# A change to a kernel

A Trainium2 kernel in Tile. Each change is traced through the code before it is run; then its result is given, and at the end why.

## The inputs

From the reference program:

~~~python
D_MODEL = 2048
BATCH = 1
SEQ = 256
DEPTH = 1
GRID_W = 64
CTX_LEN = 256
MIX_WIDTH = D_MODEL
RWKV_WIDTH = D_MODEL // 2
RWKV_HEAD = 64
RWKV_HEADS = RWKV_WIDTH // RWKV_HEAD
W_LORA = 64
A_LORA = 64
G_LORA = 128
GMLP_WIDTH = MIX_WIDTH - RWKV_WIDTH
GMLP_GROUPS = 16
GMLP_GROUP = GMLP_WIDTH // GMLP_GROUPS
CHUNK = 128
D_FF = 5632
N_MOD = 9
RWKV_IN = 3 * RWKV_WIDTH + W_LORA + A_LORA + G_LORA
IN_WIDTH = RWKV_IN + 2 * GMLP_WIDTH
RWKV_SPLITS = (RWKV_WIDTH, 2 * RWKV_WIDTH, 3 * RWKV_WIDTH,
               3 * RWKV_WIDTH + W_LORA, 3 * RWKV_WIDTH + W_LORA + A_LORA)
ALPHA = (2.0 * DEPTH) ** 0.25
BETA = (8.0 * DEPTH) ** -0.25
LN_EPS = 1e-5
GN_EPS = 64e-5
kernel_name = "hymba_rwkv7_gmlp_macaron_deepnorm_dit"
_first_inputs = setup_inputs
_narrow_inputs = setup_inputs
~~~

The reference program's inputs, by name, type and shape:

~~~text
x: float32 [1, 256, 2048]
c: float32 [1, 2048]
ctx: float32 [1, 256, 2048]
c_ctx: float32 [2048]
w_ada: float32 [1, 2048, 18432]
b_ada: float32 [1, 18432]
ln_g: float32 [1, 3, 2048]
ln_b: float32 [1, 3, 2048]
ffn_a_wi: float32 [1, 2048, 11264]
ffn_a_wo: float32 [1, 5632, 2048]
ffn_b_wi: float32 [1, 2048, 11264]
ffn_b_wo: float32 [1, 5632, 2048]
w_in: float32 [1, 2048, 5376]
mu_shift: float32 [1, 3328]
w0: float32 [1, 2, 1024]
w_up: float32 [1, 2, 64, 1024]
a0: float32 [1, 2, 1024]
a_up: float32 [1, 2, 64, 1024]
g_up: float32 [1, 128, 1024]
k_k: float32 [1, 1024]
k_a: float32 [1, 1024]
r_k: float32 [1, 16, 64]
gn_g: float32 [1, 1024]
gn_b: float32 [1, 1024]
gm_ln_g: float32 [1, 1024]
gm_ln_b: float32 [1, 1024]
gm_ws: float32 [1, 16, 128, 128]
gm_bs: float32 [1, 16, 128]
w_out: float32 [1, 2048, 2048]
~~~

## The kernel

This version passes the check below. Parts that the changes do not touch are left out, as marked.

~~~python
import math
from contextlib import ExitStack
import concourse.bass as bass
import concourse.tile as tile
from concourse import mybir
from concourse.masks import make_identity
from concourse._compat import with_exitstack
F32 = mybir.dt.float32
F32R = mybir.dt.float32r
I32 = mybir.dt.int32
AF = mybir.ActivationFunctionType
ALU = mybir.AluOpType
AX = mybir.AxisListType
P = 128
D = 2048
KT = D // P
T = 256
W2 = 2 * T
DFF = 5632
NF = DFF // P
G = 4
RW = 1024
NRT = RW // P
L = 64
NCH = W2 // L
ALPHA = 2.0 ** 0.25
KAPPA = math.exp(-0.5)
LN_EPS = 1e-5
GN_EPS = 64e-5
def fl(ap):
    names = " ".join(f"a{i}" for i in range(len(ap.shape) - 1))
    return ap.rearrange(f"p {names} -> p ({names})")
def c64(ap):
    return ap.rearrange("p (c t) -> p c t", t=L)
@with_exitstack
def tile_layer(ctx: ExitStack, tc: tile.TileContext, x, c, ctx_in, c_ctx, w_ada, b_ada, ln_g, ln_b,
# ... lines 37 to 39 left out
    const = ctx.enter_context(tc.tile_pool(name="const", bufs=1))
    hp = ctx.enter_context(tc.tile_pool(name="hp", bufs=1))
    wp = ctx.enter_context(tc.tile_pool(name="wp", bufs=3))
    sp = ctx.enter_context(tc.tile_pool(name="sp", bufs=1))
    dr = ctx.enter_context(tc.tile_pool(name="dr", bufs=2, space=bass.MemoryType.DRAM))
    psum = ctx.enter_context(tc.tile_pool(name="psum", bufs=1, space=bass.MemoryType.PSUM))
    def ps_g(name):
        return psum.tile([P, 512], F32, tag="g", name=name, bufs=2)
    def ps_s(name):
        return psum.tile([P, 512], F32, tag="s", name=name, bufs=3)
    def ps_v(name):
        return psum.tile([P, 512], F32, tag="v", name=name, bufs=3)
    def held(name, shape=(P, 512), dt=F32):
        return sp.tile(list(shape), dt, tag="held", name=name, bufs=18)
    def tmp(name, shape=(P, 512), dt=F32):
        return sp.tile(list(shape), dt, tag="tmp", name=name, bufs=12)
    def sol(name, shape=(P, 512), dt=F32):
        return sp.tile(list(shape), dt, tag="sol", name=name, bufs=8)
    def own(name, shape=(P, 512), dt=F32, bufs=1):
        return sp.tile(list(shape), dt, tag=name, name=name, bufs=bufs)
    ident = const.tile([P, P], F32, name="ident")
    make_identity(nc, ident)
    ones = const.tile([P, P], F32, name="ones")
    nc.vector.memset(ones, 1.0 / D)
    bones = const.tile([P, P], F32, name="bones")
    nc.vector.memset(bones, 0.0)
    bmean = const.tile([P, P], F32, name="bmean")
# ... lines 67 to 70 left out
    i2 = const.tile([P, 64], F32, name="i2")
    for h in range(2):
        nc.vector.tensor_copy(i2[64 * h:64 * h + 64, :], ident[64 * h:64 * h + 64, 64 * h:64 * h + 64])
    m65 = const.tile([P, NCH, L + 1], F32, name="m65")
    nc.vector.memset(m65, 1.0)
    nc.vector.memset(m65[:, :, 0:1], 0.0)
    eps_ln = const.tile([P, 1], F32, name="eps_ln")
    nc.vector.memset(eps_ln, LN_EPS)
    eps_gn = const.tile([P, 1], F32, name="eps_gn")
    nc.vector.memset(eps_gn, GN_EPS)
    it = const.tile([P, 1], I32, name="it")
    nc.gpsimd.iota(it, pattern=[[0, 1]], base=0, channel_multiplier=1)
    bit0, bit1 = {}, {}
    for b in (1, 2, 16, 32):
        bi = const.tile([P, 1], I32, name=f"bi{b}")
        nc.vector.tensor_scalar(bi, it, b, None, op0=ALU.bitwise_and)
        b1 = const.tile([P, 1], F32, name=f"bit1_{b}")
        nc.vector.tensor_copy(b1, bi)
        nc.vector.tensor_scalar(b1, b1, 1.0 / b, None, op0=ALU.mult)
        b0 = const.tile([P, 1], F32, name=f"bit0_{b}")
        nc.vector.tensor_scalar(b0, b1, -1.0, 1.0, op0=ALU.mult, op1=ALU.add)
        bit0[b], bit1[b] = b0, b1
    ma, ml = [], []
    for d in range(2):
        sg = 1 if d == 0 else -1
        m = const.tile([P, 2, L], F32, name=f"ma{d}")
# ... lines 97 to 104 left out
        for l in (16, 32):
            m = const.tile([P, L], F32, name=f"ml{d}_{l}")
# ... lines 107 to 115 left out
    def rows_of(ap):
        f = ap.rearrange(" ".join(f"a{i}" for i in range(len(ap.shape))) + " -> (" +
                         " ".join(f"a{i}" for i in range(len(ap.shape))) + ")") if len(ap.shape) > 1 else ap
        return f.rearrange("(n p) -> n p", p=P)
# ... lines 120 to 124 left out
    col = {}
    for i in (1, 0, 2):
# ... lines 127 to 129 left out
        for nm, ap, r0, nr in pk:
            nc.sync.dma_start(raw[n:n + nr, :], rows_of(ap)[r0:r0 + nr, :])
            n += nr
        pt = ps_s("ptp")
        nc.tensor.transpose(pt[:, 0:n], raw[0:n, :], ident[0:n, 0:n])
        ct = const.tile([P, P], F32, name=f"pcol{i}")
        nc.vector.tensor_copy(ct[:, 0:n], pt[:, 0:n])
        n = 0
        for nm, ap, r0, nr in pk:
# ... lines 139 to 144 left out
    modc = const.tile([P, 9, 2, KT], F32, name="modc")
    ada_v = w_ada.rearrange("o d n -> (o d) n")
    def bias_col(m):
        return col["b0"][:, 16 * m:16 * m + 16] if m < 8 else col["b1"]
    def ada(m):
        pa = ps_s("pa")
        for kt in range(KT):
            for hf in range(2):
                raw = wp.tile([P, 1024], F32, tag="raw", name="raw", bufs=RAWB)
# ... lines 154 to 161 left out
        pt = ps_s("pat")
# ... lines 163 to 172 left out
    RAWB, HIB = 3, 2
    def wsplit(src):
        _, a, b = src.shape
        raw = wp.tile([P, a, b], F32, tag="raw", name="raw", bufs=RAWB)
        nc.sync.dma_start(raw, src)
        hi = wp.tile([P, a, b], F32R, tag="whi", name="whi", bufs=HIB)
        nc.scalar.copy(hi, raw)
        lo = wp.tile([P, a, b], F32R, tag="wlo", name="wlo", bufs=HIB)
        nc.vector.tensor_tensor(lo, raw, hi.bitcast(F32), op=ALU.subtract)
        return hi, lo
    def asplit(src, hi, lo):
        nc.scalar.copy(hi, src)
        nc.vector.tensor_tensor(lo, src, hi.bitcast(F32), op=ALU.subtract)
    def mm3(o, wh, wl, ah, al, start, stop):
        nc.tensor.matmul(o, wh, ah, start=start, stop=False)
        nc.tensor.matmul(o, wh, al, start=False, stop=False)
        nc.tensor.matmul(o, wl, ah, start=False, stop=stop)
    X = [held(f"X{d}") for d in range(KT)]
    hhi = [None] * KT
    hlo = [None] * KT
    def hset(d, src, n):
        hhi[d] = hp.tile([P, n], F32R, tag=f"hhi{d}", name=f"hhi{d}")
        hlo[d] = hp.tile([P, n], F32R, tag=f"hlo{d}", name=f"hlo{d}")
        asplit(src, hhi[d], hlo[d])
# ... lines 197 to 277 left out
        pv = ps_s("pv")
        nc.tensor.matmul(pv[:, 0:n], ones, acc, start=True, stop=True)
        return rsqrt(pv[:, 0:n], eps_ln, n)
    def rsqrt(var, eps, n):
        ve = tmp("ve")[:, 0:n]
        nc.vector.tensor_scalar(ve, var, eps, None, op0=ALU.add)
        sd = tmp("sd")[:, 0:n]
        nc.scalar.activation(sd, ve, AF.Sqrt)
        r = tmp("rs")[:, 0:n]
        nc.vector.reciprocal(r, sd)
        nc.vector.tensor_tensor(ve, ve, r, op=ALU.mult)
        nc.vector.tensor_tensor(ve, ve, r, op=ALU.mult)
        nc.vector.tensor_scalar(ve, ve, -0.5, 1.5, op0=ALU.mult, op1=ALU.add)
        nc.vector.tensor_tensor(r, r, ve, op=ALU.mult)
        return r
    def ln_cols(i, ms, mt, vs):
        g, b = col["lg"][:, 16 * i:16 * i + 16], col["lb"][:, 16 * i:16 * i + 16]
        mc = const.tile([P, 2, 2, KT], F32, name=f"mc{i}")
        for v in vs:
            nc.vector.tensor_tensor(mc[:, v, 0], g, modc[:, ms, v], op=ALU.mult)
            nc.vector.tensor_tensor(mc[:, v, 1], b, modc[:, ms, v], op=ALU.mult)
            nc.vector.tensor_tensor(mc[:, v, 1], mc[:, v, 1], modc[:, mt, v], op=ALU.add)
        ag = const.tile([P, 2, KT], F32, name=f"ag{i}")
        nc.vector.tensor_scalar(ag[:, 0], g, ALPHA, None, op0=ALU.mult)
        nc.vector.tensor_scalar(ag[:, 1], b, ALPHA, None, op0=ALU.mult)
        return mc, ag
    ffn(ffn_a_wi, ffn_a_wo, W2,
        [(slice(0, T), modc[:, 2, 0]), (slice(T, W2), modc[:, 2, 1])],
        {1: lambda: ada(2), 6: lambda: ada(3), 10: lambda: ada(4), 14: lambda: ada(5),
         18: lambda: ada(6), 22: lambda: ada(7), 26: lambda: ada(8)})
    mu = col["mu"]
    omu = const.tile([P, 26], F32, name="omu")
    nc.vector.tensor_scalar(omu, mu, -1.0, 1.0, op0=ALU.mult, op1=ALU.add)
    mus = const.tile([P, 6, 26], F32, name="mus")
    nc.vector.tensor_scalar(mus[:, 0], mu, bit0[1], None, op0=ALU.mult)
    nc.vector.tensor_scalar(mus[:, 1], mu, bit1[1], None, op0=ALU.mult)
    for i in range(4):
        nc.vector.tensor_scalar(mus[:, 2 + i], mus[:, i % 2], bit1[2] if i >= 2 else bit0[2], None, op0=ALU.mult)
    rstd = ln_stats(W2)
    mc, ag = ln_cols(0, 4, 3, (0, 1))
    xscr = dr.tile([KT, P, T], F32, name="xscr", bufs=1)
    oscr = dr.tile([NRT, P, T], F32, name="oscr", bufs=1)
    for d in range(KT):
        nc.vector.tensor_tensor(X[d], X[d], rstd, op=ALU.mult)
        hm = tmp("hm")
        for v in range(2):
            nc.scalar.activation(hm[:, T * v:T * v + T], X[d][:, T * v:T * v + T], AF.Identity,
                                 scale=mc[:, v, 0, d:d + 1], bias=mc[:, v, 1, d:d + 1])
        hset(d, hm, W2)
        x1 = tmp("x1", (P, T))
        nc.gpsimd.tensor_scalar(x1, X[d][:, T:W2], ag[:, 0, d:d + 1], ag[:, 1, d:d + 1], op0=ALU.mult, op1=ALU.add)
        nc.sync.dma_start(xscr[d], x1)
    winv = w_in.rearrange("o (k p) f -> p (o k) f", p=P)
    def gemm(colbase, n, pt):
        for hf in range(2):
            wh, wl = wsplit(winv[:, 8 * hf:8 * hf + 8, colbase:colbase + P])
            for kk in range(8):
                k = 8 * hf + kk
                mm3(pt[:, 0:n], wh[:, kk, :], wl[:, kk, :], hhi[k][:, W2 - n:], hlo[k][:, W2 - n:], k == 0, k == KT - 1)
    def shifted(pt, n, j, dst):
        nc.scalar.activation(dst[:, 0:n], pt[:, 0:n], AF.Identity, scale=omu[:, j:j + 1])
        def add(o, i, m):
            nc.vector.scalar_tensor_tensor(o, i, mus[:, m, j:j + 1], o, op0=ALU.mult, op1=ALU.add)
        if n == W2:
            add(dst[:, 1:T], pt[:, 0:T - 1], 0)
            add(dst[:, 0:T - 1], pt[:, 1:T], 1)
        xd, xs = dst[:, n - T:n], pt[:, n - T:n]
        rd, rs = xd.rearrange("p (r w) -> p r w", w=64), xs.rearrange("p (r w) -> p r w", w=64)
        add(rd[:, :, 1:64], rs[:, :, 0:63], 2)
        add(rd[:, :, 0:63], rs[:, :, 1:64], 3)
        add(xd[:, 64:T], xs[:, 0:T - 64], 4)
        add(xd[:, 0:T - 64], xs[:, 64:T], 5)
    wa = own("wa")
    pt = ps_g("pwa")
    gemm(3 * RW, W2, pt)
    shifted(pt, W2, 24, wa)
    nc.scalar.activation(wa[0:64, :], wa[0:64, :], AF.Tanh)
    gl = const.tile([P, T], F32, name="gl")
    pt = ps_g("pgl")
    gemm(3 * RW + P, T, pt)
    shifted(pt, T, 25, gl)
    nc.scalar.activation(gl, gl, AF.Sigmoid)
    rp = const.tile([64, 16, 16], F32, name="rp")
# ... lines 361 to 363 left out
    t16 = [const.tile([P, 8, L], F32, name=f"t16_{d}") for d in range(2)]
    for z in t16:
        nc.gpsimd.memset(z, 0.0)
    def prep(t, d, k, r, kk, ups, kdx):
        w0c, a0c = col["w0"][:, 8 * d + t:8 * d + t + 1], col["a0"][:, 8 * d + t:8 * d + t + 1]
        zp = tmp("zp", (P, NCH, L + 1))
        pz = ps_s("pz")
        nc.tensor.matmul(pz, ups[0:64, d, :], wa[0:64, :], start=True, stop=True)
        nc.scalar.activation(zp[:, :, 1:L + 1], c64(pz), AF.Sigmoid, bias=w0c)
        pa = ps_s("pa")
        nc.tensor.matmul(pa, ups[64:128, d, :], wa[64:128, :], start=True, stop=True)
        ic = tmp("ic")
        nc.scalar.activation(ic, pa, AF.Sigmoid, bias=a0c)
        nc.vector.tensor_reduce(zp[:, :, 0], zp[:, :, 1:L // 2 + 1], axis=AX.X, op=ALU.add, negate=True)
        pf = tmp("pf", (P, NCH, L + 1))
        nc.vector.tensor_tensor_scan(fl(pf), fl(m65), fl(zp), 0.0, op0=ALU.mult, op1=ALU.add)
        sgn = -KAPPA if d == 0 else KAPPA
        e = tmp("e", (P, NCH, L + 1))
        nc.scalar.activation(fl(e), fl(pf), AF.Exp, scale=sgn)
        ei = tmp("ei", (P, NCH, L + 1))
        nc.scalar.activation(fl(ei), fl(pf), AF.Exp, scale=-sgn)
        eprev, ecur = (e[:, :, 0:L], e[:, :, 1:L + 1]) if d == 0 else (e[:, :, 1:L + 1], e[:, :, 0:L])
        first, last = (0, L) if d == 0 else (L, 0)
        wn = own("wn", (P, NCH), bufs=3)
        if d == 0:
            nc.vector.tensor_tensor(wn[:, 0:7], e[:, 0:7, last], ei[:, 1:8, first], op=ALU.mult)
        else:
            nc.vector.tensor_tensor(wn[:, 1:8], e[:, 1:8, last], ei[:, 0:7, first], op=ALU.mult)
            nc.vector.tensor_tensor(wn[:, 0:1], e[:, 0:1, last], ei[:, 7:8, first], op=ALU.mult)
        ei = ei[:, :, 1:L + 1] if d == 0 else ei[:, :, 0:L]
        kd = tmp("kd")
        nc.vector.tensor_scalar(kd, ic, -1.0, col["ka"][:, t:t + 1], op0=ALU.add, op1=ALU.mult)
        nc.vector.scalar_tensor_tensor(kd, kd, 1.0, k, op0=ALU.add, op1=ALU.mult)
        if d == 0:
            nc.gpsimd.tensor_copy(kdx, kd[:, T:W2])
        else:
            nc.gpsimd.tensor_tensor(kdx, kdx, kd[:, T:W2], op=ALU.add)
        kt = tmp("kt")
        nc.gpsimd.tensor_tensor(c64(kt), c64(kd), ei, op=ALU.mult)
        nb = tmp("nb")
        nc.gpsimd.tensor_tensor(nb, kk, ic, op=ALU.mult)
        nc.vector.scalar_tensor_tensor(c64(nb), c64(nb), -1.0, ei, op0=ALU.mult, op1=ALU.mult)
        ac = tmp("ac", (P, 4, L))
        nc.gpsimd.tensor_tensor(ac, c64(kk)[:, 0:4], eprev[:, 0:4], op=ALU.mult)
        ar = held("ar", (P, 2, 4, L))
        nc.gpsimd.tensor_tensor(ar[:, 0], c64(kk)[:, 4:8], eprev[:, 4:8], op=ALU.mult)
        nc.vector.tensor_tensor(ar[:, 1], c64(r), ecur[:, 4:8], op=ALU.mult)
        amc = held("amc", (P, 2, 2, 2, L))
        amx = [held(f"amx{h}", (P, 2, 2, 2, L)) for h in range(2)]
        for h in range(2):
            hs = slice(64 * h, 64 * h + 64)
            for half in range(2):
                px = ps_s("px")
                w = L * (1 + half)
                for g in range(2):
                    for q in range(2):
                        cc = 2 * g + q
                        rhs = ar[hs, :, cc, :] if half else ac[hs, cc, :]
                        for m, lh in enumerate((nb, kt)):
                            o = (2 * g + m) * w
                            s0 = L * (4 * half + cc)
                            nc.tensor.matmul(px[64 * q:64 * q + 64, o:o + w], lh[hs, s0:s0 + L], rhs, start=True, stop=True)
                if half:
                    nc.vector.tensor_tensor(amx[h].rearrange("p g m a t -> p (g m) (a t)"),
                                            px.rearrange("p (x t) -> p x t", t=2 * L),
                                            fl(ma[d]).unsqueeze(1).to_broadcast([P, 4, 2 * L]), op=ALU.mult)
                else:
                    nc.vector.tensor_tensor(amc[:, h].rearrange("p g m t -> p (g m) t"),
                                            px[:, 0:256].rearrange("p (x t) -> p x t", t=L),
                                            ma[d][:, 0:1, :].to_broadcast([P, 4, L]), op=ALU.mult)
        rhs = [held(f"rhs{i}", (P, 2, 2, 2, 64)) for i in range(2)]
        nbt = held("nbt", (P, 4, P))
        ktt = held("ktt", (P, 4, P))
        pt = ps_s("pt")
        for g in range(4):
            src = (ac if g < 2 else ar[:, 0])[:, 2 * (g % 2):2 * (g % 2) + 2]
            nc.tensor.transpose(pt[:, P * g:P * g + P], fl(src), ident)
        for i in range(2):
            nc.scalar.copy(rhs[i][:, :, :, 1, :], pt[:, 256 * i:256 * i + 256].rearrange("p (g h c) -> p g h c", g=2, h=2))
        for src, dst in ((nb, nbt), (kt, ktt)):
            pt = ps_s("pt")
            for g in range(4):
                nc.tensor.transpose(pt[:, P * g:P * g + P], src[:, P * g:P * g + P], ident)
            nc.scalar.copy(fl(dst), pt)
        return dict(wn=wn, ar=ar, amc=amc, amx=amx, rhs=rhs, nbt=nbt, ktt=ktt)
    def small_inverse(d, s):
        a1 = tmp("a1", (P, 2, 4, L))
        for h in range(2):
            if d == 0:
                nc.gpsimd.tensor_copy(a1[:, h, 0:2, :], s["amc"][:, h, :, 0, :])
                nc.gpsimd.tensor_copy(a1[:, h, 2:4, :], s["amx"][h][:, :, 0, 0, :])
            else:
                nc.vector.transpose(a1[:, h, 0:2, :], s["amc"][:, h, :, 0, :])
                nc.vector.transpose(a1[:, h, 2:4, :], s["amx"][h][:, :, 0, 0, :])
        scr = dr.tile([P, 8, L], F32, tag="scr", name="scr")
        nc.sync.dma_start(scr, a1.rearrange("p h g t -> p (h g) t"))
        gat = own("gat", (64, 16, 16))
        for i in range(8):
            b = i % 4
            nc.sync.dma_start(gat[8 * i:8 * i + 8], scr[16 * i:16 * i + 16, :, 16 * b:16 * b + 16].rearrange("s j t -> j s t"))
        sub = own("sub", (64, 16, 16))
        for i in range(1, 16):
            nc.vector.tensor_tensor(sub[:, 0:i, 0:i], rp[:, 0:i, 0:i],
                                    gat[:, 0:i, i].unsqueeze(1).to_broadcast([64, i, i]), op=ALU.mult)
            nc.vector.tensor_reduce(rp[:, 0:i, i], sub[:, 0:i, 0:i], axis=AX.X, op=ALU.add)
        scr2 = dr.tile([64, 16, 16], F32, tag="scr2", name="scr2")
        nc.sync.dma_start(scr2, rp)
        for i in range(8):
            b = i % 4
            nc.sync.dma_start(t16[d][16 * i:16 * i + 16, :, 16 * b:16 * b + 16],
                              scr2[8 * i:8 * i + 8].rearrange("j s t -> s j t"))
    def solve(d, s, vt, y):
        amc, amx, ar, rhs, nbt, ktt, wn = (s[n] for n in ("amc", "amx", "ar", "rhs", "nbt", "ktt", "wn"))
        def a1(h, g):
            return amc[:, h, g, 0, :] if g < 2 else amx[h][:, g - 2, 0, 0, :]
        def aak(h, g):
            return amc[:, h, g, 1, :] if g < 2 else amx[h][:, g - 2, 1, 0, :]
        oth = sol("oth", (P, 8, L))
        nc.vector.transpose(oth, t16[d])
        R, Dn = (t16[d], oth) if d == 0 else (oth, t16[d])
        for l in (16, 32):
            pX = ps_v("pX")
            for i in range(8):
                for q in range(2):
                    qs = slice(64 * q, 64 * q + 64)
                    nc.tensor.matmul(pX[qs, L * i:L * i + L], a1(i // 4, i % 4)[qs], Dn[qs, i, :], start=True, stop=True)
            Xl = sol("Xl", (P, 8, L))
            nc.vector.tensor_tensor(Xl, pX.rearrange("p (i t) -> p i t", t=L),
                                    ml[d][l].unsqueeze(1).to_broadcast([P, 8, L]), op=ALU.mult)
            pR = ps_v("pR")
            for i in range(8):
                for q in range(2):
                    qs = slice(64 * q, 64 * q + 64)
                    nc.tensor.matmul(pR[qs, L * i:L * i + L], Xl[qs, i, :], R[qs, i, :], start=True, stop=True)
            Rn = sol("Rn", (P, 8, L))
            nc.vector.tensor_tensor(fl(Rn), pR, fl(R), op=ALU.add)
            R = Rn
            if l == 16:
                Dn = sol("Dn", (P, 8, L))
                nc.vector.transpose(Dn, R)
        pv = ps_v("pav")
        for i in range(8):
            h, g = i // 4, i % 4
            j = 2 * g + h
            for q in range(2):
                qs = slice(64 * q, 64 * q + 64)
                nc.tensor.matmul(pv[qs, 64 * j:64 * j + 64], aak(h, g)[qs], vt[qs, g, 64 * h:64 * h + 64], start=True, stop=True)
        for i in range(2):
            nc.scalar.copy(rhs[i][:, :, :, 0, :], pv[:, 256 * i:256 * i + 256].rearrange("p (g h c) -> p g h c", g=2, h=2))
        upt = []
        for half in range(2):
            pu = ps_v("pu")
            for g in range(2):
                for h in range(2):
                    o = (g * 2 + h) * 128
                    for q in range(2):
                        qs = slice(64 * q, 64 * q + 64)
                        nc.tensor.matmul(pu[qs, o:o + 128], R[qs, 4 * h + 2 * half + g, :],
                                         rhs[half][qs, g, h].rearrange("p a c -> p (a c)"), start=True, stop=True)
            u = sol("upt", (P, 2, 2, 2, 64))
            nc.scalar.copy(fl(u), pu)
            upt.append(u)
        gi = sol("gi", (P, 4, 2, 64))
        wc = sol("wc", (P, 4, 2, 64))
        qy = sol("qy", (P, 2, 2, 2, L))
        qt, yl = qy[:, 0], qy[:, 1]
        order = list(range(8)) if d == 0 else [3, 2, 1, 0, 7, 6, 5, 4]
        end = order[-1]
        w4 = wn.rearrange("p (g q) -> p g q", q=2)
        arx = ar[:, 1].rearrange("p (g q) t -> p g q t", q=2)
        yv = y.rearrange("p (g q t) -> p g q t", g=2, q=2)
        for q in range(2):
            qs = slice(64 * q, 64 * q + 64)
            pg = ps_v("pg")
            for g in range(4):
                u = upt[g // 2]
                for h in range(2):
                    hs = slice(64 * h, 64 * h + 64)
                    o = g * 128
                    nc.tensor.matmul(pg[hs, o:o + 64], u[qs, g % 2, h, 1, :], nbt[qs, g, hs], start=True, stop=True)
                    nc.tensor.matmul(pg[hs, o + 64:o + 128], nbt[qs, g, hs], u[qs, g % 2, h, 0, :], start=True, stop=False)
                    nc.tensor.matmul(pg[hs, o + 64:o + 128], ktt[qs, g, hs], vt[qs, g, hs], start=False, stop=True)
            pgv = pg.rearrange("p (g m c) -> p g m c", g=4, m=2)
            nc.vector.tensor_tensor(gi[:, :, q, :], pgv[:, :, 0, :], i2.unsqueeze(1).to_broadcast([P, 4, 64]), op=ALU.add)
            gs = [g for g in range(4) if 2 * g + q != end]
            for ga, gb in ([(gs[0], gs[-1] + 1)] if len(gs) == gs[-1] + 1 - gs[0] else [(0, 2), (3, 4)]):
                nc.vector.tensor_tensor(wc[:, ga:gb, q, :], pgv[:, ga:gb, 1, :],
                                        w4[:, ga:gb, q:q + 1].to_broadcast([P, gb - ga, 64]), op=ALU.mult)
            pq = ps_v("pq")
            for g in range(2):
                for h in range(2):
                    hs = slice(64 * h, 64 * h + 64)
                    o = g * 128
                    nc.tensor.matmul(pq[hs, o:o + 64], upt[1][qs, g, h, 1, :], amx[h][qs, g, 0, 1, :], start=True, stop=True)
                    nc.tensor.matmul(pq[hs, o + 64:o + 128], upt[1][qs, g, h, 0, :], amx[h][qs, g, 0, 1, :], start=True, stop=False)
                    nc.tensor.matmul(pq[hs, o + 64:o + 128], vt[qs, 2 + g, hs], amx[h][qs, g, 1, 1, :], start=False, stop=True)
            pqv = pq[:, 0:256].rearrange("p (g m c) -> p g m c", g=2, m=2)
            nc.vector.tensor_tensor(qt[:, :, q, :], pqv[:, :, 0, :], arx[:, :, q, :], op=ALU.add)
            if d == 0:
                nc.scalar.copy(yl[:, :, q, :], pqv[:, :, 1, :])
            else:
                nc.vector.tensor_tensor(yl[:, :, q, :], pqv[:, :, 1, :], yv[:, :, q, :], op=ALU.add)
        S = None
        for n, cc in enumerate(order):
            g, q = cc // 2, cc % 2
            if cc >= 4:
                py = ps_v("py")
                for h in range(2):
                    hs = slice(64 * h, 64 * h + 64)
                    nc.tensor.matmul(py[hs, 0:L], S[hs, :], qt[hs, g - 2, q, :], start=True, stop=True)
                nc.vector.tensor_tensor(yv[:, g - 2, q, :], py[:, 0:L], yl[:, g - 2, q, :], op=ALU.add)
            if n == 7:
                break
            if S is None:
                S = wc[:, g, q, :]
                continue
            pS = ps_v("pS")
            for h in range(2):
                hs = slice(64 * h, 64 * h + 64)
                nc.tensor.matmul(pS[hs, 0:64], gi[hs, g, q, :], S[hs, :], start=True, stop=True)
            Sn = own("S", (P, 64), bufs=2)
            nc.vector.scalar_tensor_tensor(Sn, pS[:, 0:64], wn[:, cc:cc + 1], wc[:, g, q, :], op0=ALU.mult, op1=ALU.add)
            S = Sn
    def project(t):
        k, v, r = own("xk", bufs=XB), own("xv", bufs=XB), own("xr", (P, T), bufs=XB)
        for j, n, dst in ((8 + t, W2, k), (16 + t, W2, v), (t, T, r)):
            pt = ps_g("pp")
            gemm(P * j, n, pt)
            shifted(pt, n, j, dst)
        return k, v, r
    XB = 1
    def rwkv_in(t, k, v, r):
        ups = own("ups", (P, 2, P), bufs=2)
        for d in range(2):
            nc.sync.dma_start(ups[0:64, d, :], w_up[0, d, :, P * t:P * t + P])
            nc.sync.dma_start(ups[64:128, d, :], a_up[0, d, :, P * t:P * t + P])
        kkr = tmp("kkr")
        nc.scalar.activation(kkr, k, AF.Identity, scale=col["kk"][:, t:t + 1])
        sq = tmp("sq")
        nc.scalar.activation(sq, kkr, AF.Square)
        hs = ps_s("hs")
        nc.tensor.matmul(hs, bones, sq, start=True, stop=True)
        nrm = tmp("nrm")
        nc.scalar.activation(nrm, hs, AF.Sqrt)
        nc.vector.tensor_scalar(nrm, nrm, 1e-12, None, op0=ALU.max)
        nc.vector.reciprocal(nrm, nrm)
        kk = own("kk")
        nc.gpsimd.tensor_tensor(kk, kkr, nrm, op=ALU.mult)
        pt = ps_s("ptv")
        for g in range(4):
            nc.tensor.transpose(pt[:, P * g:P * g + P], v[:, P * g:P * g + P], ident)
        vt = own("vt", (P, 4, P))
        nc.scalar.copy(fl(vt), pt)
        kdx = own("kdx", (P, T))
        st = []
        for d in range(2):
            s = prep(t, d, k, r, kk, ups, kdx)
            small_inverse(d, s)
            st.append(s)
        nc.vector.scalar_tensor_tensor(kdx, r, col["rk"][:, t:t + 1], kdx, op0=ALU.mult, op1=ALU.mult)
        pb = ps_s("pb")
        nc.tensor.matmul(pb[:, 0:T], bones, kdx, start=True, stop=True)
        bon = own("bon", (P, T))
        nc.vector.tensor_tensor(bon, pb[:, 0:T], v[:, T:W2], op=ALU.mult)
        return st, vt, bon
    def rwkv_out(t, st, vt, bon):
        y = own("y", (P, T))
        for d in range(2):
            solve(d, st[d], vt, y)
        gup = own("gup", (P, P))
        nc.sync.dma_start(gup, g_up[0, :, P * t:P * t + P])
        pm = ps_s("pm")
        nc.tensor.matmul(pm[:, 0:T], bmean, y, start=True, stop=True)
        nc.vector.tensor_tensor(y, y, pm[:, 0:T], op=ALU.subtract)
        sq = tmp("sq")
        nc.scalar.activation(sq[:, 0:T], y, AF.Square)
        pv = ps_s("pv")
        nc.tensor.matmul(pv[:, 0:T], bmean, sq[:, 0:T], start=True, stop=True)
        rs = rsqrt(pv[:, 0:T], eps_gn, T)
        nc.vector.tensor_tensor(y, y, rs, op=ALU.mult)
        nc.vector.scalar_tensor_tensor(y, y, col["gg"][:, t:t + 1], bon, op0=ALU.mult, op1=ALU.add)
        pg = ps_s("pgt")
        nc.tensor.matmul(pg[:, 0:T], gup, gl, start=True, stop=True)
        o = tmp("o", (P, T))
        nc.vector.scalar_tensor_tensor(o, y, col["gb"][:, t:t + 1], pg[:, 0:T], op0=ALU.add, op1=ALU.mult)
        nc.sync.dma_start(oscr[t], o)
    kvr = project(0)
    for t in range(NRT):
        st = rwkv_in(t, *kvr)
        if t + 1 < NRT:
            kvr = project(t + 1)
        rwkv_out(t, *st)
    ub = 3 * RW + 2 * P
    O = [None] * KT
    for j in range(NRT):
        pt = ps_g("pu1")
        gemm(ub + P * j, T, pt)
        O[NRT + j] = held(f"O{j}", (P, T))
        nc.scalar.activation(O[NRT + j], pt[:, 0:T], AF.Gelu_apprx_tanh)
    lnv = [gm_ln_g.rearrange("o n -> (o n)"), gm_ln_b.rearrange("o n -> (o n)")]
    gv = {}
    for cb in range(2):
        pts = [ps_g("pgv") for _ in range(2)]
        for k2 in range(KT // 2):
            wh, wl = wsplit(winv[:, 2 * k2:2 * k2 + 2, ub + RW + 512 * cb:ub + RW + 512 * cb + 512])
            for kk in range(2):
                k = 2 * k2 + kk
                for i in range(2):
                    s = slice(T + P * i, T + P * i + P)
                    mm3(pts[i], hhi[k][:, s], hlo[k][:, s], wh[:, kk, :], wl[:, kk, :], k == 0, k == KT - 1)
        glg, glb = tmp("glg"), tmp("glb")
        nc.sync.dma_start(glg, lnv[0][512 * cb:512 * cb + 512].partition_broadcast(P))
        nc.sync.dma_start(glb, lnv[1][512 * cb:512 * cb + 512].partition_broadcast(P))
        for i in range(2):
            z = held("gv")
            gv[i, cb] = z
            nc.scalar.activation(z, pts[i], AF.Gelu_apprx_tanh)
            g3 = z.rearrange("p (g c) -> p g c", c=64)
            mean = own("gmean", (P, 8))
            nc.vector.tensor_reduce(mean, g3, axis=AX.X, op=ALU.add)
            nc.vector.tensor_scalar(mean, mean, 1.0 / 64, None, op0=ALU.mult)
            nc.vector.tensor_tensor(g3, g3, mean.unsqueeze(2).to_broadcast([P, 8, 64]), op=ALU.subtract)
            sq = tmp("gsq")
            nc.scalar.activation(sq, z, AF.Square)
            var = own("gvar", (P, 8))
            nc.vector.tensor_reduce(var, sq.rearrange("p (g c) -> p g c", c=64), axis=AX.X, op=ALU.add)
            nc.vector.tensor_scalar(var, var, 1.0 / 64, None, op0=ALU.mult)
            rs = rsqrt(var, eps_ln, 8)
            nc.vector.tensor_tensor(g3, g3, rs.unsqueeze(2).to_broadcast([P, 8, 64]), op=ALU.mult)
            nc.gpsimd.tensor_tensor(z, z, glg, op=ALU.mult)
            nc.gpsimd.tensor_tensor(z, z, glb, op=ALU.add)
    for j in range(NRT):
# ... lines 696 to 698 left out
        pt = ps_s("pws")
# ... lines 700 to 722 left out
    X = []
# ... lines 724 to 738 left out
        xs = X[d]
        nc.vector.tensor_tensor(xs, xs, rstd, op=ALU.mult)
        hm = tmp("hm")[:, 0:T]
        nc.scalar.activation(hm, xs, AF.Identity, scale=mc[:, 1, 0, d:d + 1], bias=mc[:, 1, 1, d:d + 1])
# ... lines 743 to 760 left out
_INS = ["x", "c", "ctx", "c_ctx", "w_ada", "b_ada", "ln_g", "ln_b", "ffn_a_wi", "ffn_a_wo", "ffn_b_wi", "ffn_b_wo",
        "w_in", "mu_shift", "w0", "w_up", "a0", "a_up", "g_up", "k_k", "k_a", "r_k", "gn_g", "gn_b",
        "gm_ln_g", "gm_ln_b", "gm_ws", "gm_bs", "w_out"]
_OUTS = [((1, T, D), "float32")]
def kernel(**inputs):
# ... lines 766 to 772 left out
    for name in _INS:
        a = _np.ascontiguousarray(inputs[name])
        arrays[f"in_{name}_dram"] = a
        args.append(nc.dram_tensor(f"in_{name}_dram", a.shape, _mybir.dt.from_np(a.dtype), kind="ExternalInput").ap())
    for i, (shape, dtype) in enumerate(_OUTS):
        dt = _mybir.dt.from_np(_np.dtype(dtype))
        args.append(nc.dram_tensor(f"out_{i}_dram", shape, dt, kind="ExternalOutput").ap())
# ... lines 780 to 784 left out
~~~

## The check

Each version is built for the chip and then run in the instruction-level simulator with its race detector on. The run must end, and the outputs must be finite and agree with the reference within bounds. A version can fail by a data race, a semaphore race, a deadlock, NaN or inf, wrong values, a read of memory that it has not written, or a refusal by the build. The simulator fills memory that was never written with NaN and refuses most reads of bytes that still belong to an earlier tile. Tile gives a tile its slot at its first write; tiles of one tag take their slots in the order in which the code first writes them, while other ready work may be reordered; a deadlock over slots is found when the kernel is built. The race detector takes semaphore waits and drains, with what follows from them, as order. Queue order serves between TensorE's matmuls and transposes, except in the row-tile case below; on another engine it does not order a compute instruction's write after an earlier compute instruction's read, whatever the distance. It also counts as data races, when nothing orders them, two engines on one PSUM bank and 32-partition quadrant, reads included; two matmuls from different row tiles of one tiling mode into one bank and quadrant; and two Pool instructions in which different Q7 cores both read or both write the same 16 partitions, the cores being counted from each operand's start partition. A wait on an engine's compute instruction covers its earlier compute instructions. Most reads of SBUF or PSUM bytes last written under another tensor's name are refused, padding included.

## Change 1, to the kernel above

~~~diff
--- before.py
+++ after.py
@@ -49,12 +49,13 @@
         return psum.tile([P, 512], F32, tag="s", name=name, bufs=3)
     def ps_v(name):
         return psum.tile([P, 512], F32, tag="v", name=name, bufs=3)
+    HELD, TMPS, SOLS = 20, 11, 8
     def held(name, shape=(P, 512), dt=F32):
-        return sp.tile(list(shape), dt, tag="held", name=name, bufs=18)
+        return sp.tile(list(shape), dt, tag="held", name=name, bufs=HELD)
     def tmp(name, shape=(P, 512), dt=F32):
-        return sp.tile(list(shape), dt, tag="tmp", name=name, bufs=12)
+        return sp.tile(list(shape), dt, tag="tmp", name=name, bufs=TMPS)
     def sol(name, shape=(P, 512), dt=F32):
-        return sp.tile(list(shape), dt, tag="sol", name=name, bufs=8)
+        return sp.tile(list(shape), dt, tag="sol", name=name, bufs=SOLS)
     def own(name, shape=(P, 512), dt=F32, bufs=1):
         return sp.tile(list(shape), dt, tag=name, name=name, bufs=bufs)
     ident = const.tile([P, P], F32, name="ident")
@@ -317,6 +318,7 @@
     mc, ag = ln_cols(0, 4, 3, (0, 1))
     xscr = dr.tile([KT, P, T], F32, name="xscr", bufs=1)
     oscr = dr.tile([NRT, P, T], F32, name="oscr", bufs=1)
+    pscr = dr.tile([NRT, 3, P, W2], F32, name="pscr", bufs=1)
     for d in range(KT):
         nc.vector.tensor_tensor(X[d], X[d], rstd, op=ALU.mult)
         hm = tmp("hm")
@@ -364,7 +366,7 @@
     t16 = [const.tile([P, 8, L], F32, name=f"t16_{d}") for d in range(2)]
     for z in t16:
         nc.gpsimd.memset(z, 0.0)
-    def prep(t, d, k, r, kk, ups, kdx):
+    def prep(t, d, k, r, kk, vt, ups, kdx):
         w0c, a0c = col["w0"][:, 8 * d + t:8 * d + t + 1], col["a0"][:, 8 * d + t:8 * d + t + 1]
         zp = tmp("zp", (P, NCH, L + 1))
         pz = ps_s("pz")
@@ -403,34 +405,40 @@
         nb = tmp("nb")
         nc.gpsimd.tensor_tensor(nb, kk, ic, op=ALU.mult)
         nc.vector.scalar_tensor_tensor(c64(nb), c64(nb), -1.0, ei, op0=ALU.mult, op1=ALU.mult)
+        ar = tmp("ar", (P, 2, 4, L))
+        nc.gpsimd.tensor_tensor(ar[:, 0], c64(kk)[:, 4:8], eprev[:, 4:8], op=ALU.mult)
+        nc.vector.tensor_tensor(ar[:, 1], c64(r), ecur[:, 4:8], op=ALU.mult)
         ac = tmp("ac", (P, 4, L))
         nc.gpsimd.tensor_tensor(ac, c64(kk)[:, 0:4], eprev[:, 0:4], op=ALU.mult)
-        ar = held("ar", (P, 2, 4, L))
-        nc.gpsimd.tensor_tensor(ar[:, 0], c64(kk)[:, 4:8], eprev[:, 4:8], op=ALU.mult)
-        nc.vector.tensor_tensor(ar[:, 1], c64(r), ecur[:, 4:8], op=ALU.mult)
-        amc = held("amc", (P, 2, 2, 2, L))
-        amx = [held(f"amx{h}", (P, 2, 2, 2, L)) for h in range(2)]
-        for h in range(2):
-            hs = slice(64 * h, 64 * h + 64)
-            for half in range(2):
-                px = ps_s("px")
-                w = L * (1 + half)
-                for g in range(2):
-                    for q in range(2):
-                        cc = 2 * g + q
-                        rhs = ar[hs, :, cc, :] if half else ac[hs, cc, :]
-                        for m, lh in enumerate((nb, kt)):
-                            o = (2 * g + m) * w
+        rt = own("rt", (P, 4, L), bufs=4)
+        nc.gpsimd.tensor_copy(rt, ar[:, 1])
+        a1 = held("a1", (P, 2, 4, L))
+        aak = tmp("aak", (P, 2, 4, L))
+        arm = held("arm", (P, 2, 2, 2, L))
+        for half in (1, 0):
+            pxs = [ps_s("px") for _ in range(2)]
+            w = L * (1 + half)
+            for g in range(2):
+                for m, lh in enumerate((nb, kt)):
+                    o = (2 * m + g) * w
+                    for h in range(2):
+                        hs = slice(64 * h, 64 * h + 64)
+                        for q in range(2):
+                            cc = 2 * g + q
+                            rhs = ar[hs, :, cc, :] if half else ac[hs, cc, :]
                             s0 = L * (4 * half + cc)
-                            nc.tensor.matmul(px[64 * q:64 * q + 64, o:o + w], lh[hs, s0:s0 + L], rhs, start=True, stop=True)
+                            nc.tensor.matmul(pxs[h][64 * q:64 * q + 64, o:o + w], lh[hs, s0:s0 + L], rhs, start=True, stop=True)
+            for h in range(2):
+                mk = ma[d][:, 0:1, :].to_broadcast([P, 2, L])
                 if half:
-                    nc.vector.tensor_tensor(amx[h].rearrange("p g m a t -> p (g m) (a t)"),
-                                            px.rearrange("p (x t) -> p x t", t=2 * L),
-                                            fl(ma[d]).unsqueeze(1).to_broadcast([P, 4, 2 * L]), op=ALU.mult)
+                    pv = pxs[h].rearrange("p (m g a t) -> p m g a t", m=2, g=2, a=2)
+                    nc.vector.tensor_tensor(arm[:, :, h], pv[:, :, :, 1, :],
+                                            ma[d][:, 1, :].unsqueeze(1).unsqueeze(1).to_broadcast([P, 2, 2, L]), op=ALU.mult)
+                    pa = pv[:, :, :, 0, :]
                 else:
-                    nc.vector.tensor_tensor(amc[:, h].rearrange("p g m t -> p (g m) t"),
-                                            px[:, 0:256].rearrange("p (x t) -> p x t", t=L),
-                                            ma[d][:, 0:1, :].to_broadcast([P, 4, L]), op=ALU.mult)
+                    pa = pxs[h][:, 0:256].rearrange("p (m g t) -> p m g t", m=2, g=2)
+                nc.vector.tensor_tensor(a1[:, h, 2 * half:2 * half + 2], pa[:, 0], mk, op=ALU.mult)
+                nc.vector.tensor_tensor(aak[:, h, 2 * half:2 * half + 2], pa[:, 1], mk, op=ALU.mult)
         rhs = [held(f"rhs{i}", (P, 2, 2, 2, 64)) for i in range(2)]
         nbt = held("nbt", (P, 4, P))
         ktt = held("ktt", (P, 4, P))
@@ -445,16 +453,21 @@
             for g in range(4):
                 nc.tensor.transpose(pt[:, P * g:P * g + P], src[:, P * g:P * g + P], ident)
             nc.scalar.copy(fl(dst), pt)
-        return dict(wn=wn, ar=ar, amc=amc, amx=amx, rhs=rhs, nbt=nbt, ktt=ktt)
+        pt = ps_s("pak")
+        for g in range(4):
+            for h in range(2):
+                o = 64 * (2 * g + h)
+                for q in range(2):
+                    qs = slice(64 * q, 64 * q + 64)
+                    nc.tensor.matmul(pt[qs, o:o + 64], aak[qs, h, g, :], vt[qs, g, 64 * h:64 * h + 64], start=True, stop=True)
+        for i in range(2):
+            nc.scalar.copy(rhs[i][:, :, :, 0, :], pt[:, 256 * i:256 * i + 256].rearrange("p (g h c) -> p g h c", g=2, h=2))
+        return dict(wn=wn, rt=rt, a1=a1, arm=arm, rhs=rhs, nbt=nbt, ktt=ktt)
     def small_inverse(d, s):
-        a1 = tmp("a1", (P, 2, 4, L))
-        for h in range(2):
-            if d == 0:
-                nc.gpsimd.tensor_copy(a1[:, h, 0:2, :], s["amc"][:, h, :, 0, :])
-                nc.gpsimd.tensor_copy(a1[:, h, 2:4, :], s["amx"][h][:, :, 0, 0, :])
-            else:
-                nc.vector.transpose(a1[:, h, 0:2, :], s["amc"][:, h, :, 0, :])
-                nc.vector.transpose(a1[:, h, 2:4, :], s["amx"][h][:, :, 0, 0, :])
+        a1 = s["a1"]
+        if d == 1:
+            a1 = tmp("a1t", (P, 2, 4, L))
+            nc.vector.transpose(fl(a1), fl(s["a1"]))
         scr = dr.tile([P, 8, L], F32, tag="scr", name="scr")
         nc.sync.dma_start(scr, a1.rearrange("p h g t -> p (h g) t"))
         gat = own("gat", (64, 16, 16))
@@ -473,11 +486,7 @@
             nc.sync.dma_start(t16[d][16 * i:16 * i + 16, :, 16 * b:16 * b + 16],
                               scr2[8 * i:8 * i + 8].rearrange("j s t -> s j t"))
     def solve(d, s, vt, y):
-        amc, amx, ar, rhs, nbt, ktt, wn = (s[n] for n in ("amc", "amx", "ar", "rhs", "nbt", "ktt", "wn"))
-        def a1(h, g):
-            return amc[:, h, g, 0, :] if g < 2 else amx[h][:, g - 2, 0, 0, :]
-        def aak(h, g):
-            return amc[:, h, g, 1, :] if g < 2 else amx[h][:, g - 2, 1, 0, :]
+        a1, arm, rt, rhs, nbt, ktt, wn = (s[n] for n in ("a1", "arm", "rt", "rhs", "nbt", "ktt", "wn"))
         oth = sol("oth", (P, 8, L))
         nc.vector.transpose(oth, t16[d])
         R, Dn = (t16[d], oth) if d == 0 else (oth, t16[d])
@@ -486,7 +495,7 @@
             for i in range(8):
                 for q in range(2):
                     qs = slice(64 * q, 64 * q + 64)
-                    nc.tensor.matmul(pX[qs, L * i:L * i + L], a1(i // 4, i % 4)[qs], Dn[qs, i, :], start=True, stop=True)
+                    nc.tensor.matmul(pX[qs, L * i:L * i + L], a1[qs, i // 4, i % 4, :], Dn[qs, i, :], start=True, stop=True)
             Xl = sol("Xl", (P, 8, L))
             nc.vector.tensor_tensor(Xl, pX.rearrange("p (i t) -> p i t", t=L),
                                     ml[d][l].unsqueeze(1).to_broadcast([P, 8, L]), op=ALU.mult)
@@ -501,15 +510,6 @@
             if l == 16:
                 Dn = sol("Dn", (P, 8, L))
                 nc.vector.transpose(Dn, R)
-        pv = ps_v("pav")
-        for i in range(8):
-            h, g = i // 4, i % 4
-            j = 2 * g + h
-            for q in range(2):
-                qs = slice(64 * q, 64 * q + 64)
-                nc.tensor.matmul(pv[qs, 64 * j:64 * j + 64], aak(h, g)[qs], vt[qs, g, 64 * h:64 * h + 64], start=True, stop=True)
-        for i in range(2):
-            nc.scalar.copy(rhs[i][:, :, :, 0, :], pv[:, 256 * i:256 * i + 256].rearrange("p (g h c) -> p g h c", g=2, h=2))
         upt = []
         for half in range(2):
             pu = ps_v("pu")
@@ -530,18 +530,22 @@
         order = list(range(8)) if d == 0 else [3, 2, 1, 0, 7, 6, 5, 4]
         end = order[-1]
         w4 = wn.rearrange("p (g q) -> p g q", q=2)
-        arx = ar[:, 1].rearrange("p (g q) t -> p g q t", q=2)
+        arx = rt.rearrange("p (g q) t -> p g q t", q=2)
         yv = y.rearrange("p (g q t) -> p g q t", g=2, q=2)
         for q in range(2):
             qs = slice(64 * q, 64 * q + 64)
             pg = ps_v("pg")
             for g in range(4):
                 u = upt[g // 2]
+                o = g * 128
                 for h in range(2):
                     hs = slice(64 * h, 64 * h + 64)
-                    o = g * 128
                     nc.tensor.matmul(pg[hs, o:o + 64], u[qs, g % 2, h, 1, :], nbt[qs, g, hs], start=True, stop=True)
+                for h in range(2):
+                    hs = slice(64 * h, 64 * h + 64)
                     nc.tensor.matmul(pg[hs, o + 64:o + 128], nbt[qs, g, hs], u[qs, g % 2, h, 0, :], start=True, stop=False)
+                for h in range(2):
+                    hs = slice(64 * h, 64 * h + 64)
                     nc.tensor.matmul(pg[hs, o + 64:o + 128], ktt[qs, g, hs], vt[qs, g, hs], start=False, stop=True)
             pgv = pg.rearrange("p (g m c) -> p g m c", g=4, m=2)
             nc.vector.tensor_tensor(gi[:, :, q, :], pgv[:, :, 0, :], i2.unsqueeze(1).to_broadcast([P, 4, 64]), op=ALU.add)
@@ -551,12 +555,16 @@
                                         w4[:, ga:gb, q:q + 1].to_broadcast([P, gb - ga, 64]), op=ALU.mult)
             pq = ps_v("pq")
             for g in range(2):
+                o = g * 128
                 for h in range(2):
                     hs = slice(64 * h, 64 * h + 64)
-                    o = g * 128
-                    nc.tensor.matmul(pq[hs, o:o + 64], upt[1][qs, g, h, 1, :], amx[h][qs, g, 0, 1, :], start=True, stop=True)
-                    nc.tensor.matmul(pq[hs, o + 64:o + 128], upt[1][qs, g, h, 0, :], amx[h][qs, g, 0, 1, :], start=True, stop=False)
-                    nc.tensor.matmul(pq[hs, o + 64:o + 128], vt[qs, 2 + g, hs], amx[h][qs, g, 1, 1, :], start=False, stop=True)
+                    nc.tensor.matmul(pq[hs, o:o + 64], upt[1][qs, g, h, 1, :], arm[qs, 0, h, g, :], start=True, stop=True)
+                for h in range(2):
+                    hs = slice(64 * h, 64 * h + 64)
+                    nc.tensor.matmul(pq[hs, o + 64:o + 128], upt[1][qs, g, h, 0, :], arm[qs, 0, h, g, :], start=True, stop=False)
+                for h in range(2):
+                    hs = slice(64 * h, 64 * h + 64)
+                    nc.tensor.matmul(pq[hs, o + 64:o + 128], vt[qs, 2 + g, hs], arm[qs, 1, h, g, :], start=False, stop=True)
             pqv = pq[:, 0:256].rearrange("p (g m c) -> p g m c", g=2, m=2)
             nc.vector.tensor_tensor(qt[:, :, q, :], pqv[:, :, 0, :], arx[:, :, q, :], op=ALU.add)
             if d == 0:
@@ -585,14 +593,16 @@
             nc.vector.scalar_tensor_tensor(Sn, pS[:, 0:64], wn[:, cc:cc + 1], wc[:, g, q, :], op0=ALU.mult, op1=ALU.add)
             S = Sn
     def project(t):
-        k, v, r = own("xk", bufs=XB), own("xv", bufs=XB), own("xr", (P, T), bufs=XB)
-        for j, n, dst in ((8 + t, W2, k), (16 + t, W2, v), (t, T, r)):
+        for i, (j, n) in enumerate(((8 + t, W2), (16 + t, W2), (t, T))):
             pt = ps_g("pp")
             gemm(P * j, n, pt)
-            shifted(pt, n, j, dst)
-        return k, v, r
-    XB = 1
-    def rwkv_in(t, k, v, r):
+            z = own("gx", bufs=2)
+            shifted(pt, n, j, z)
+            nc.sync.dma_start(pscr[t, i, :, 0:n], z[:, 0:n])
+    def rwkv_in(t):
+        k, v, r = own("xk"), own("xv"), own("xr", (P, T))
+        for i, z in enumerate((k, v, r)):
+            nc.sync.dma_start(z, pscr[t, i, :, 0:T if i == 2 else W2])
         ups = own("ups", (P, 2, P), bufs=2)
         for d in range(2):
             nc.sync.dma_start(ups[0:64, d, :], w_up[0, d, :, P * t:P * t + P])
@@ -612,18 +622,18 @@
         pt = ps_s("ptv")
         for g in range(4):
             nc.tensor.transpose(pt[:, P * g:P * g + P], v[:, P * g:P * g + P], ident)
-        vt = own("vt", (P, 4, P))
+        vt = own("vt", (P, 4, P), bufs=2)
         nc.scalar.copy(fl(vt), pt)
         kdx = own("kdx", (P, T))
         st = []
         for d in range(2):
-            s = prep(t, d, k, r, kk, ups, kdx)
+            s = prep(t, d, k, r, kk, vt, ups, kdx)
             small_inverse(d, s)
             st.append(s)
         nc.vector.scalar_tensor_tensor(kdx, r, col["rk"][:, t:t + 1], kdx, op0=ALU.mult, op1=ALU.mult)
         pb = ps_s("pb")
         nc.tensor.matmul(pb[:, 0:T], bones, kdx, start=True, stop=True)
-        bon = own("bon", (P, T))
+        bon = own("bon", (P, T), bufs=2)
         nc.vector.tensor_tensor(bon, pb[:, 0:T], v[:, T:W2], op=ALU.mult)
         return st, vt, bon
     def rwkv_out(t, st, vt, bon):
@@ -647,12 +657,13 @@
         o = tmp("o", (P, T))
         nc.vector.scalar_tensor_tensor(o, y, col["gb"][:, t:t + 1], pg[:, 0:T], op0=ALU.add, op1=ALU.mult)
         nc.sync.dma_start(oscr[t], o)
-    kvr = project(0)
-    for t in range(NRT):
-        st = rwkv_in(t, *kvr)
-        if t + 1 < NRT:
-            kvr = project(t + 1)
-        rwkv_out(t, *st)
+    st = {}
+    for t in range(NRT + 1):
+        if t < NRT:
+            project(t)
+            st[t] = rwkv_in(t)
+        if t > 0:
+            rwkv_out(t - 1, *st[t - 1])
     ub = 3 * RW + 2 * P
     O = [None] * KT
     for j in range(NRT):
~~~

### Trace

1. Hunks in order.
- Tags: `held` 18→20, `tmp` 12→11, `sol` stays 8.
- New DRAM tile `pscr` [8,3,128,512].
- `prep`: takes `vt`; `ar` moves to `tmp`; new `rt` (bufs 4), `a1` and `arm` (held), `aak` (tmp); two `px` tiles live; the `pav` matmuls move here as `pak`.
- `small_inverse`: uses `s["a1"]` directly, or a transposed `a1t`.
- `solve`: new indices; `pav` block removed; `pg`/`pq` matmuls regrouped by h.
- `project` writes `gx` (bufs 2) to `pscr`; `rwkv_in` loads k, v, r from it.
- `vt` and `bon` get bufs 2.
- Main loop: `project(t)`, `rwkv_in(t)`, then `rwkv_out(t-1)`.

2. Can `held` carry two tiles t at once? Per `prep` the write order is arm, a1, rhs0, rhs1, nbt, ktt: 6 tiles. Two directions give 12 per t. The old code had 8 per direction, 16 of 18. The X tiles are last read in the `xscr` loop, so they are free by then. The last readers of all six sit in `solve`.
- t=0: `rwkv_in(0)` takes 12 of 20.
- t=1: prep(1,0) takes 6 more (18). prep(1,1) takes arm and a1 (20). Its rhs0, rhs1, nbt, ktt need 4 slots that only solve(0, st[0]) can free, and that is written later, in `rwkv_out(0)`.

This is a cycle only if solve(0, st[0]) depends on something behind the blocked writes, since other ready work may be reordered. Its slots are `sol`, `ps_v`, `own("S")` and `y`, tags that `prep` does not use. Slot order alone does not block it. Its data dependences are step 3.

3. Which tiles shared across t does `solve` read? `t16` is allocated once: `t16 = [const.tile([P, 8, L], F32, name=f"t16_{d}") for d in range(2)]`. It is not touched by the diff and not part of `st`.
- Writer: `nc.sync.dma_start(t16[d][16 * i:16 * i + 16, :, 16 * b:16 * b + 16], scr2[...])` in `small_inverse`, called from `rwkv_in`.
- Readers: `nc.vector.transpose(oth, t16[d])`, and `R` or `Dn` in `solve`.
- Old order: in(0), out(0), in(1), out(1). Each solve read its own inverse.
- New order: in(0), in(1), out(0), in(2), out(1), …, in(7), out(6), out(7).

Dependences follow the order of the code, so out(0) reads the `t16` written by in(1). In the middle, out(3) reads the blocks of tile 4. Only out(7) reads its own. The blocks come from `a1`, which depends on k, `kk` and the decay of the head columns of t, so they differ from tile to tile. For t=0..6 the solve combines `a1` of tile t with diagonal inverses of tile t+1. The accesses are ordered and the bytes are written under the name `t16`, so no race or unwritten read is raised; the values are simply those of another head pair, for 7 of 8 RWKV tiles.

4. Does that new dependence close a slot cycle? solve(0, st[0]) now waits on small_inverse(0) of t=1. That needs a1 of prep(1,0), held number 14 of 20, plus `gat` and `sub`, both freed inside `small_inverse`. It runs, and frees 6 held slots; prep(1,1) needs 4. solve(1, st[0]) waits on small_inverse(1) of t=1, which needs a1 (held number 20) and `a1t` (tmp). Held does not stop it.

5. `wn` has `bufs=3` and the diff leaves it so, while `rt` got 4. The order is wn(0,0), wn(0,1), wn(1,0), wn(1,1). The fourth needs wn(0,0) released, whose last reader is the `Sn` update in solve(0, st[0]). By step 4 that solve needs only prep(1,0) and its inverse, `vt`(0) and `y`. `y` is a fresh slot at t=0. So it completes, and wn(1,1) is written. Does anything needed by it queue behind wn(1,1)? Its tags are `sol`, `v`, `S`, `y`, none written in prep(1,1). At t=2, wn(2,0) needs wn(0,1) freed by solve(1, st[0]), which precedes in code. wn(2,1) needs solve(0, st[1]), which needs `y` freed by `rwkv_out(0)`, earlier in code. Its first `sol` writes follow those of out(0). The chain is serial but has no cycle.

6. `tmp` with 11 slots in `prep`. The writes are zp, ic, pf, e, ei, kd, kt, nb, ar, ac, aak: 11. zp dies at the scan, pf after the two Exp, ic after nb. While wn(1,1) is blocked, e and ei stay pinned. While rhs/nbt/ktt are blocked, at most ar, ac, nb, kt and aak stay pinned. That is at most 7 with `a1t` as the eighth. The tmp tiles of `rwkv_out(0)` (`sq`, `ve`, `sd`, `rs`, `o`) are written after `a1t` in code, and solve itself uses none. No block arises here. `ffn` and `ln_stats` also use `tmp`, and their lines are left out.

7. PSUM tag `s`, 3 slots. Two `pxs` are live per half; each is freed by DVE reads into arm, a1, aak, which have slots. `pt` in prep(1,1) then blocks on rhs, and up to three `s` tiles stay pinned until solve(0) frees held; solve uses `v` only. `pm` of `rwkv_out(0)` comes after `pb` of in(1), which needs nothing from the tail of out(0): `bon` has 2 slots, and `kdx`, `xk`, `kk` are freed within `rwkv_in`. Resolved without a cycle.

8. Row tiles. `pxs[h]` is written only by operands on `hs`, so each row tile has its own bank; q selects output partitions 0–63 or 64–127. In `pak`, row tile qs writes output partitions qs, so the two row tiles never meet in a quadrant. `pg` and `pq` are allocated per q and fed from one row tile.

9. Regrouped accumulation in `pg`. The Trainium skill, "PSUM — Partial Sum Buffer", says a first matmul clears the written-bits of the bank only in the quadrants it writes. Between `start=True, stop=False` for h=0 (partitions 0–63) and its closing matmul lies only the h=1 start on partitions 64–127. The h=0 bits survive. `pq` has the same shape of order.

10. Indices. `o = (2 * m + g) * w` matches `(m g a t)` at w=128 (512 columns) and `(m g t)` at w=64 (256 columns). `arm[:, :, h]` is [P, m, g, t], and `arm[qs, 0, h, g, :]` equals the old `amx[h][qs, g, 0, 1, :]`. `a1[:, h, 2*half+g]` matches `a1[qs, i // 4, i % 4, :]`. `pak` offset `64 * (2 * g + h)` equals the old `64 * j`. Both halves of rhs are written before `pu`. `pscr[t, 2, :, 0:T]` is written and read over 256 columns only; `z[:, 0:n]` is fully written by `shifted`. GpSimd's `rt` copy is SBUF to SBUF.

11. SBUF growth per partition: held +2×2048 = 4096; tmp −2080; rt 4×1024 = 4096; gx 4096; vt +2048; bon +1024. Net +13280 bytes. The total cannot be formed, because allocations in the omitted lines are unknown.

12. Weighing. The slot chains of steps 4–7 resolve by reordering, so no build deadlock shows there. An SBUF refusal is not shown by the printed lines. The `t16` overwrite of step 3 is certain on every schedule. The wrong inverses are still inverses of unit triangular blocks, and y passes through a group norm, so the output should stay finite. The forecast is finite values that miss the reference.

Verdict before the run: it gives wrong values (chance of passing: 3 in 100).

### Result

The version was refused by the build.

~~~text
ValueError: Not enough space for pool "sp" with 108.5 kb per partition, max_allocated=0 in MemoryType.SB. There was 98.96875 kb per partition left
  Pool allocated at kernel.py:43
  line 792, in kernel: tile_layer(tc, *args)
~~~

## Trying a fix

The message gives pool "sp" 108.5 kb against 98.96875 kb left: 9.53125 kb too much. Counted from the code, `held` takes 40, `tmp` 22.34375, `sol` 16, and the `own` tags 30.15625. The change added 12.96875 of these; before it the sum was 95.53125. A repair must free space while two tiles t stay in flight. `wn` allows three directions at once, so 18 `held` and three `rt` suffice; one `gx`, one `ups`, and `gat` and `sub` in `tmp` slots bring the saving to 10 kb. `sol` and `tmp` stay as they are because left-out lines may use them. Step 3's `t16` overwrite is mended too: `scr2` keeps each inverse in DRAM, and `solve` loads it.

~~~diff
--- before.py
+++ after.py
@@ -50,5 +50,5 @@
     def ps_v(name):
         return psum.tile([P, 512], F32, tag="v", name=name, bufs=3)
-    HELD, TMPS, SOLS = 20, 11, 8
+    HELD, TMPS, SOLS = 18, 11, 8
     def held(name, shape=(P, 512), dt=F32):
         return sp.tile(list(shape), dt, tag="held", name=name, bufs=HELD)
@@ -411,5 +411,5 @@
         ac = tmp("ac", (P, 4, L))
         nc.gpsimd.tensor_tensor(ac, c64(kk)[:, 0:4], eprev[:, 0:4], op=ALU.mult)
-        rt = own("rt", (P, 4, L), bufs=4)
+        rt = own("rt", (P, 4, L), bufs=3)
         nc.gpsimd.tensor_copy(rt, ar[:, 1])
         a1 = held("a1", (P, 2, 4, L))
@@ -471,21 +471,23 @@
         scr = dr.tile([P, 8, L], F32, tag="scr", name="scr")
         nc.sync.dma_start(scr, a1.rearrange("p h g t -> p (h g) t"))
-        gat = own("gat", (64, 16, 16))
+        gat = tmp("gat", (64, 16, 16))
         for i in range(8):
             b = i % 4
             nc.sync.dma_start(gat[8 * i:8 * i + 8], scr[16 * i:16 * i + 16, :, 16 * b:16 * b + 16].rearrange("s j t -> j s t"))
-        sub = own("sub", (64, 16, 16))
+        sub = tmp("sub", (64, 16, 16))
         for i in range(1, 16):
             nc.vector.tensor_tensor(sub[:, 0:i, 0:i], rp[:, 0:i, 0:i],
                                     gat[:, 0:i, i].unsqueeze(1).to_broadcast([64, i, i]), op=ALU.mult)
             nc.vector.tensor_reduce(rp[:, 0:i, i], sub[:, 0:i, 0:i], axis=AX.X, op=ALU.add)
-        scr2 = dr.tile([64, 16, 16], F32, tag="scr2", name="scr2")
+        scr2 = dr.tile([64, 16, 16], F32, tag="scr2", name="scr2", bufs=4)
         nc.sync.dma_start(scr2, rp)
+        s["scr2"] = scr2
+    def solve(d, s, vt, y):
+        a1, arm, rt, rhs, nbt, ktt, wn = (s[n] for n in ("a1", "arm", "rt", "rhs", "nbt", "ktt", "wn"))
+        scr2 = s["scr2"]
         for i in range(8):
             b = i % 4
             nc.sync.dma_start(t16[d][16 * i:16 * i + 16, :, 16 * b:16 * b + 16],
                               scr2[8 * i:8 * i + 8].rearrange("j s t -> s j t"))
-    def solve(d, s, vt, y):
-        a1, arm, rt, rhs, nbt, ktt, wn = (s[n] for n in ("a1", "arm", "rt", "rhs", "nbt", "ktt", "wn"))
         oth = sol("oth", (P, 8, L))
         nc.vector.transpose(oth, t16[d])
@@ -597,5 +599,5 @@
             pt = ps_g("pp")
             gemm(P * j, n, pt)
-            z = own("gx", bufs=2)
+            z = own("gx")
             shifted(pt, n, j, z)
             nc.sync.dma_start(pscr[t, i, :, 0:n], z[:, 0:n])
@@ -604,5 +606,5 @@
         for i, z in enumerate((k, v, r)):
             nc.sync.dma_start(z, pscr[t, i, :, 0:T if i == 2 else W2])
-        ups = own("ups", (P, 2, P), bufs=2)
+        ups = own("ups", (P, 2, P))
         for d in range(2):
             nc.sync.dma_start(ups[0:64, d, :], w_up[0, d, :, P * t:P * t + P])
~~~

Pool "sp" falls to 98.5 kb, 0.46875 under the limit. The fourth direction waits for `solve(0, st[0])`, which now reads only its own tile's `scr2` and takes no `tmp` or `s` slot, so no cycle shows. The remaining risks are 11 `tmp` slots in the left-out lines, where 12 served before, and a slot deadlock that the scheduler finds. Neither is visible in the printed code, so passing is likely. Chance of passing: 77 in 100.

The patched version passed the check.

The run confirms that pool `sp` now fits and that the whole patch passes in the simulator, not on a chip. It cures the space fault. No run tested the `t16` hunks alone, nor each saving. Given up are two slots of `held`, the fourth slot of `rt`, the own slots of `gat` and `sub`, and the second buffers of `gx` and `ups`; `t16` is now loaded inside `solve`. `bon` at one buffer would save 1 kb more.

## Why change 1 failed

Tile gives each tag `bufs` slots, each sized to the largest tile of the tag, whether or not the slots are ever live together; all tags of a pool must fit in what the other pools leave. Before the change the tags of `sp` fitted with 3.4375 kb (3520 bytes) to spare, so the growth alone, 13280 bytes, decided the case.

On a chip. The build refuses this version, so no program exists and nothing reaches a chip.

The trace in hindsight. Step 11 had the growth right, +13280 bytes, then stopped: "The total cannot be formed, because allocations in the omitted lines are unknown." Omitted lines can only add space, so the printed tiles give a lower bound.

`sp` sums to 111104 bytes. `hset` holds 32 tiles of 2048 in `hp`, 65536. With `RAWB, HIB = 3, 2`, `wp` holds seven slots of 4096, 28672. In `const`, `t16`, `m65`, the four [P, P] constants and the `pcol` tiles alone take 9760. The sum is 215072. The Trainium skill, "SBUF — State Buffer", gives about 208 KiB (212992 bytes) usable per partition once the descriptor scratch is reserved.

Step 12's "An SBUF refusal is not shown by the printed lines" is therefore false. A build refusal also comes before any value, so it outranks the `t16` fault of step 3. That fault is sound reading of the code; the patched version mends it as well, but no run showed it alone.

To carry over. When a change raises `bufs`, adds tags or enlarges a tag's largest tile in an SBUF pool, sum slots × largest tile for every printed tag without `offset=` of every SBUF pool open at the same time as a lower bound and compare it with the roughly 208 KiB usable per partition. Where lines are left out, a sum below that does not show that the version fits. Do this before ranking run-time faults, since a refusal for space comes first.
